# A change to a kernel

A Trainium2 kernel in raw Bass. Each change is traced through the code before it is run; then its result is given, and at the end why.

## The inputs

From the reference program:

~~~python
D_MODEL = 1024
BATCH = 1
SEQ = 1024
DEPTH = 1
SSM_WIDTH = D_MODEL // 2
SSM_GROUP = 16
SSM_GROUPS = SSM_WIDTH // SSM_GROUP
SSM_STATE = 64
SSM_CHUNK_MAX = 512
DT_MIN = 1e-3
DT_MAX = 1e-1
ATTN_HEADS = 8
HEAD_DIM = 64
ATTN_WIDTH = ATTN_HEADS * HEAD_DIM
IDX_HEADS = 8
IDX_DIM = 64
IDX_SCALE = (IDX_HEADS * IDX_DIM) ** -0.5
TOPK_MAX = 256
Q_BLOCK = 128
RMS_EPS = 1e-6
IN_WIDTHS = (
    SSM_WIDTH,
    SSM_WIDTH,
    ATTN_WIDTH,
    HEAD_DIM,
    HEAD_DIM,
    ATTN_WIDTH,
    IDX_HEADS * IDX_DIM,
    IDX_DIM,
    IDX_HEADS,
    D_MODEL,
    D_MODEL,
)
IN_COLS = sum(IN_WIDTHS)
IN_SPLITS = tuple(int(s) for s in np.cumsum(IN_WIDTHS)[:-1])
D_MIX = 2 * D_MODEL
D_ATT = D_MIX // 2
ATT_HEAD_DIM = 64
ATT_HEADS = D_ATT // ATT_HEAD_DIM
ATT_STEPS = 128
DILATIONS = (1, 4, 16)
D_SSM = D_MIX - D_ATT
SSM_HEAD_DIM = 64
SSM_HEADS = D_SSM // SSM_HEAD_DIM
SSM_GROUPS_2 = 2
SSM_STATE_2 = 128
CONV_WIDTH = 4
CHUNK = 128
NORM_EPS = 1e-5
def setup_inputs(seed=0):
    out = dict(first_inputs(seed))
    for name, value in second_inputs(seed + 1).items():
        if name != "x":
            out[name + "_2"] = value
    return out
def setup_inputs(seed=0):
    import zlib
    import numpy as np
    out = dict(_drawn_inputs(seed))
    spreads = {}
    factors = {'norm_g': 8.0,
     'b_mod': 8.0,
     'a_re': 64.0,
     'a_im': 64.0,
     'b_re': 64.0,
     'b_im': 64.0,
     'c_re': 64.0,
     'c_im': 64.0,
     'log_dt': 64.0,
     'b_glu': 50.274,
     'conv_b_2': 3.46,
     'ln_b_2': 2.676}
    for name, (base, spread) in spreads.items():
        noise = np.random.default_rng([zlib.crc32(name.encode()), seed]).standard_normal(out[name].shape)
        drawn = base * np.exp(spread * noise) if base else spread * noise
        out[name] = __import__('jax').numpy.asarray(drawn.astype(out[name].dtype))
    for name, factor in factors.items():
        out[name] = (out[name] * factor).astype(out[name].dtype)
    return out
~~~

## The kernel

This version passes the check below. Parts that the changes do not touch are left out, as marked.

~~~python
from contextlib import ExitStack
import numpy as np
import concourse.bass as bass
from concourse import mybir
F32 = mybir.dt.float32
BF16 = mybir.dt.bfloat16
ALU = mybir.AluOpType
ACT = mybir.ActivationFunctionType
AX_X = mybir.AxisListType.X
P = 128
SEQ = 1024
D = 1024
KD = D // P
NT = SEQ // P
# ... lines 15 to 19 left out
SUB = 4
# ... lines 21 to 23 left out
DH = 64
TOPK = 256
IDX_SCALE = 512.0 ** -0.5
# ... lines 27 to 31 left out
RUN = P // RES
FAR = 7 * RUN
WINDOW = FAR + 2 * P
CHUNK = 128
CONV_TILES = 12
# ... lines 37 to 63 left out
def weight_plan():
    loads = ["small", "qi", "q", "xa", "za", "ga0", "ga1", "gb0", "glu",
             "zb", "ao", "gb1", "gate0", "gate1", "bo", "out0", "out1", "xbc0", "xbc1", "xbc2", "zs0", "zs1"]
    loads += ["pair0", "woS0", "woS1"] + [f"pair{j}" for j in range(1, 8)] + ["woA0", "woA1"]
    return loads
# ... lines 69 to 75 stand in the diff
    for j in range(8):
        count[f"pair{j}"] = len(PAIR_UNITS)
    units, first = [], {}
    for name in LOADS:
        first[name] = len(units)
# ... lines 81 to 85 left out
    a = first["xbc1"]
    first = {name: u + 3 * (u >= a) for name, u in first.items()}
    first["dt"] = a
    units[a:a] = [("dt", i) for i in range(3)]
    a = first["xbc2"]
# ... lines 91 to 99 stand in the diff
SPLIT_LOADS = [n for n in LOADS if n not in WHOLE]
LOW, HIGH = 0, 1
PRODUCTS = ((LOW, HIGH), (HIGH, LOW), (HIGH, HIGH))
# ... lines 103 to 126 left out
def layer_kernel(nc, x, mods, loads, params, consts, rows, alibi, out, x2_dram, gates_dram, q_dram, sums_dram):
    ctx = ExitStack()
    with ctx:
        def sb(name, shape):
            return ctx.enter_context(nc.sbuf_tensor(name, shape, F32))
        def sem(name):
            return ctx.enter_context(nc.semaphore(name))
        W = sb("W", [P, 2, LOADW])
        hT = sb("hT", [P, KD, SEQ])
        arena = sb("arena", [P, 31744])
# ... lines 137 to 139 left out
        ps = ctx.enter_context(nc.psum_tensor("ps", [P, 8, BANK], F32))
        def area(a, n, pattern=None, **k):
            v = arena[:, a:a + n]
            return v.rearrange(pattern, **k) if pattern else v
        def par(name):
            return pk[:, PARAMS[name]]
# ... lines 146 to 163 left out
        ident, tri, ones = con("ident"), con("tri"), con("ones")
# ... lines 165 to 202 left out
        Z = area(0, 8192, "p (t d) -> p t d", t=NT)
        xs = area(8192, 8192, "p (t d) -> p t d", t=NT)
        mixS = area(8192, 8192, "p (f t) -> p f t", f=KD)
        BTf = area(16384, 2048, "p (g t) -> p g t", g=2)
        CTf = area(18432, 2048, "p (g t) -> p g t", g=2)
        Btok = area(20480, 2048, "p (t g n) -> p t g n", t=NT, g=2)
        raw = [area(22528 + 1028 * s, 1028) for s in range(2)]
        acc = [area(24584 + 1024 * s, 1024) for s in range(2)]
        cxs = [area(26632 + 1024 * s, 1024) for s in range(2)]
        decay = [area(22528 + 1024 * s, 1024, "p (h l) -> p h l", h=8) for s in range(2)]
# ... lines 213 to 223 stand in the diff
        squared = area(28288, 512)
        TB = [area(28672 + 512 * x, WINDOW) for x in range(2)]
        dist, nlog = (pk[:, PARAMS["br"].start + WINDOW * n:PARAMS["br"].start + WINDOW * (n + 1)] for n in range(2))
        res = area(0, 8192, "p (t d) -> p t d", t=NT)
# ... lines 228 to 238 left out
        ssp = little(64)
# ... lines 240 to 257 left out
        dtr, dtv, adt, cst, ecs, dte, ctot = (small_junk[:, 128 * q:128 * q + 128] for q in range(7))
# ... lines 259 to 270 left out
        s_free = sem("unit_evacuated")
# ... lines 272 to 326 left out
        s_back = [sem(f"{n}_gate_back") for n in ("first", "second")]
        s_ht2 = sem("second_hT_written")
        s_dtv = sem("dt_vector")
        s_dtw = sem("dt_weights_kept")
        s_dta = sem("dt_scalar")
        s_conv = sem("channels_convolved")
        s_silu = sem("channels_activated")
        s_ct = sem("channels_transposed")
        s_xs = sem("channels_placed")
# ... lines 336 to 349 stand in the diff
                  ("att", ("squares", "mean", "root", "inverse")))}
        s_alibi = sem("alibi_loaded")
        s_ln = [sem(f"layernorm_{w}") for w in ("var", "root", "row")]
        s_out = sem("output_stored")
        s_att = [{w: sem(f"att1_{w}") for w in ("scores", "biased", "exp", "inverse", "scaled", "transposed", "copied",
                                                "weighted", "read")},
                 {w: sem(f"att2_{w}") for w in ("scores", "biased", "exp", "inverse", "scaled", "transposed", "copied",
                                                "weighted", "read")}]
        block = ctx.enter_context(nc.Block())
        def unit_end(name):
            return max(u for u, (load, _) in enumerate(UNITS) if load == name) + 1
# ... lines 361 to 366 stand in the diff
            q = u - FIRST["ga0"]
            return q % 2, q // 2
        def sc_at(i):
# ... lines 370 to 412 left out
        def _(sp):
            def load(n):
                if n >= 2:
                    sp.wait_ge(s_unit, unit_end(LOADS[n - 2]))
                    if n == 2:
                        sp.wait_ge(s_dtw, 1)
                else:
# ... lines 420 to 428 stand in the diff
            nc.sync.dma_start(XR0[:, 4:8, :], x[512:1024].rearrange("(t p) d -> p t d", p=P)).then_inc(s_x[1], 16)
            nc.sync.dma_start(ck[:, 0:256], consts[:, 0:256]).then_inc(s_con, 16)
            for m in range(4):
# ... lines 432 to 435 left out
            for n in range(1, len(LOADS)):
                load(n)
                name = LOADS[n - 1]
                if name == "xbc2":
                    sp.wait_ge(s_cume, 1)
                    nc.sync.dma_start(sums_dram, sumsT).then_inc(s_sums, 16)
                    sp.wait_ge(s_sums, 16)
# ... lines 443 to 449 stand in the diff
                        sp.wait_ge(s_free, FIRST["q"] + i + 1)
                        at_ = (i // 2) * SEQ + (i % 2) * 512
                        nc.sync.dma_start(q_dram[:, at_:at_ + 512], q_stage[i % 2]).then_inc(s_qst[i % 2], 16)
                if name == "zb":
                    for slot in range(2):
                        sp.wait_ge(s_qst[slot], 16 * 4)
                    nc.sync.dma_start(qT1.rearrange("p f t -> p (f t)"), q_dram).then_inc(s_qback, 16)
                if name in SPILLED:
                    for u in range(FIRST[name], unit_end(name)):
                        slot, _ = spill_slot(u)
                        at_ = (4 * int(name[2]) + UNITS[u][1] // 2) * SEQ + (UNITS[u][1] % 2) * 512
                        sp.wait_ge(s_free, u + 1)
                        nc.sync.dma_start(gates_dram[int(name[1] == "b"), :, at_:at_ + 512], stage[slot])\
                            .then_inc(s_spill[slot], 16)
            for t in range(NT):
                sp.wait_ge(s_ln[2], t + 1)
                nc.sync.dma_start(out[t * P:(t + 1) * P, :], res[:, t, :]).then_inc(s_out, 16)
            sp.wait_ge(s_out, 16 * NT)
        @block.gpsimd
        def _(pool):
            chain = [0]
            def link(ins):
                chain[0] += 1
                ins.then_inc(s_g, 1)
                pool.wait_ge(s_g, chain[0])
            def mult(o, a, b):
                return nc.gpsimd.tensor_tensor(o, a, b, ALU.mult)
# ... lines 477 to 517 left out
            def turns(b):
# ... lines 519 to 525 left out
                nc.gpsimd.tensor_tensor(sinT, cosT, sinT, ALU.subtract).then_inc(s_turn, 1)
                pool.wait_ge(s_turn, b + 1)
            def gelu_low(b):
                pool.wait_ge(s_ya, b + 1)
                v = yaT[:, b, :]
                nc.gpsimd.tensor_tensor(low(v), v, high(v), ALU.subtract).then_inc(s_yalow, 1)
# ... lines 532 to 547 left out
            for c in range(8):
# ... lines 549 to 551 left out
                pool.wait_ge(s_free, FIRST["glu"] + 2 * c + 2)
                link(mult(a, a, za))
                link(mult(za, a, s))
                nc.gpsimd.tensor_tensor(low(za), za, high(za), ALU.subtract).then_inc(s_comb, 1)
# ... lines 556 to 558 left out
            for i in range(16):
                if i == 4:
                    split("gb1")
                pool.wait_ge(s_free, FIRST["ao"] + i + 1)
# ... lines 563 to 565 left out
            def gated_low(m):
                i, j = items1[m][2:]
                pool.wait_ge(s_att[0]["read"], m + 1)
                v = ybT[:, j, i * P:(i + 1) * P]
                nc.gpsimd.tensor_tensor(low(v), v, high(v), ALU.subtract).then_inc(s_yblow, 1)
# ... lines 571 to 586 left out
            for i in range(16):
                pool.wait_ge(s_free, FIRST["bo"] + i + 1)
# ... lines 589 to 597 left out
            for i in range(16):
                name, t = OUT_ORDER[i]
                pool.wait_ge(s_free, FIRST["out0"] + i + 1)
# ... lines 601 to 607 left out
            nc.gpsimd.dma_start(nlog, alibi[1]).then_inc(s_alibi, 16)
            for t in range(NT):
                pool.wait_ge(s_x2, t + 1)
# ... lines 611 to 622 stand in the diff
            split("pair1")
            def pair_done(j):
                if j:
# ... lines 626 to 629 left out
                for half in range(2):
                    pool.wait_ge(s_yg, 2 * j + half + 1)
                    v = mixA[:, j, half * 512:half * 512 + 512]
                    nc.gpsimd.tensor_tensor(low(v), v, high(v), ALU.subtract).then_inc(s_alow, 1)
# ... lines 634 to 636 left out
            for j in range(8):
                if j >= 1:
                    pair_done(j - 1)
                if j == 7:
                    pool.wait_ge(s_unit, unit_end("pair7"))
                    pool.wait_ge(s_x2st, 16 * NT)
# ... lines 643 to 653 left out
        def _(pe):
            mm = nc.tensor.matmul
            def operands(name, i):
# ... lines 657 to 683 left out
                if name in ("out0", "out1", "zs0", "zs1"):
                    src = mT if name[0] == "o" else hT
# ... lines 686 to 690 left out
                if name[:2] == "wo":
                    src = mixS if name[2] == "S" else mixA
                    return KD, [(full, lambda k: acts(src, k, i * P, P), lambda k: weights(KD, k, 0, 512))]
                return KD, [(full, lambda k: weights(KD, k, (i // 2) * P, P), lambda k: acts(hT, k, half, 512))]
            def unit(u, share=None):
# ... lines 696 to 704 left out
                if before is not None and share != 1:
                    pe.wait_ge(s_free, before + 1)
                if name == "small" and i >= 4:
                    pe.wait_ge(s_free, FIRST["small"] + 2)
# ... lines 709 to 714 left out
                if name == "sums":
                    pe.wait_ge(s_con2, 16)
                    pe.wait_ge(s_dtv, 3)
                    mm(ps[:, unit_bank(u), 0:128], tri, adt, start=True, stop=True)
                    mm(ps[:, unit_bank(u), 128:256], ones, adt, start=True, stop=True)
                    mm(ps[:, unit_bank(u), 256:384], adt, tri, start=True, stop=True).then_inc(s_unit, 1)
                    return
                if name == "dt" and i == 2:
                    pe.wait_ge(s_free, FIRST["dt"] + 2)
# ... lines 724 to 736 left out
                for (cols, lhs, rhs), span in spans:
                    for k in span:
# ... lines 739 to 745 left out
                        for a, b in PRODUCTS:
                            last = mm(o, left[:, :, a], right[:, :, b], start=(k == 0 and (a, b) == PRODUCTS[0]),
                                      stop=(k == steps - 1 and (a, b) == PRODUCTS[-1]))
                if share != 0:
                    last.then_inc(s_unit, 1)
# ... lines 751 to 769 stand in the diff
                def weigh(m, g, b0, nb):
                    i = items[m][2]
                    pe.wait_ge(sems["copied"], 2 * g + 2)
                    if b0 == 0 and m >= 1:
                        pe.wait_ge(sems["read"], m)
# ... lines 775 to 815 left out
            def window_attention(sems, items, filler):
                def scores(n):
                    j, i = items[n][3], items[n][2]
                    if i == 0:
                        pe.wait_ge(s_free, FIRST[f"pair{j}"] + 4)
# ... lines 821 to 827 left out
                    if far:
                        for r in range(RES):
                            for x in range(2):
                                at_ = i * P + RUN * r
# ... lines 832 to 835 left out
                def turn(m):
                    i, g = items[m][2], item_group[m]
                    far, near = far_keys(i), min(i + 1, 2)
                    for x in range(2):
# ... lines 840 to 843 left out
                        for back in range(near):
                            b = near_place(i, back)
                            at_ = far + (near - 1 - back) * P
# ... lines 847 to 867 left out
                def weigh(m):
# ... lines 869 to 871 left out
                        pe.wait_ge(sems["read"], m // 2)
# ... lines 873 to 882 left out
                    for c in range(0, far_turned(i), P):
                        n = min(P, far_turned(i) - c)
                        for r in range(RES):
                            for x in range(2):
                                at_ = 2 * P + c + RUN * r
# ... lines 888 to 953 left out
            pe.wait_ge(s_free, unit_end("xa"))
# ... lines 955 to 997 left out
            pe.wait_ge(s_free, unit_end("ao"))
# ... lines 999 to 1008 left out
            pe.wait_ge(s_att[0]["read"], 32)
# ... lines 1010 to 1032 left out
            unit(FIRST["xbc0"])
            unit(FIRST["xbc0"] + 1)
            turn_x2(range(8, 16))
# ... lines 1036 to 1048 stand in the diff
                if ct == 4:
                    units("dt")
                if ct == 8:
                    units("sums")
# ... lines 1053 to 1095 stand in the diff
            def next_pair(n, place):
                j, i = n // 8 + 1, n % 8
                if j < 8 and n < 64:
                    u = FIRST[f"pair{j}"]
                    unit(u + i, place)
            pe.wait_ge(s_free, unit_end("woS1"))
            window_attention(s_att[1], items2, next_pair)
            pe.wait_ge(s_att[1]["read"], 32)
# ... lines 1104 to 1110 left out
            last.then_inc(s_nrm["att"][0], 1)
# ... lines 1112 to 1117 left out
        def _(act):
            A = nc.scalar.activation
            chain = [0]
            def link(ins):
                chain[0] += 1
                ins.then_inc(s_a, 1)
                act.wait_ge(s_a, chain[0])
            def evac(u):
# ... lines 1126 to 1140 left out
                elif name == "xa":
# ... lines 1142 to 1148 left out
                    last.then_inc(s_free, 2)
# ... lines 1150 to 1222 left out
            def pair_attention(sems, items, tiles, width, extra):
                for n in range(len(items)):
                    keys = width(items[n][2])
                    for x in range(2):
                        act.wait_ge(sems["biased"], 2 * n + x + 1)
                        t = tiles["rows"][n % 2][x][:, 0:keys]
                        A(t, t, ACT.Exp, bias=mneg4[:, (n % 2) * 2 + x:(n % 2) * 2 + x + 1], scale=-1.0,
                          accum_out=den[:, (n % 2) * 2 + x:(n % 2) * 2 + x + 1]).then_inc(sems["exp"], 1)
# ... lines 1231 to 1239 left out
            for half in range(2):
# ... lines 1241 to 1243 left out
                for t in range(4):
                    last = A(square_junk[t], XR0[:, 4 * half + t, :], ACT.Square,
                             accum_out=ss[:, 4 * half + t:4 * half + t + 1])
# ... lines 1247 to 1270 left out
            for n in range(6 * HEADS1):
# ... lines 1272 to 1276 left out
                A(relu_sl[n % 2][:, 0:keys], ps[:, b:b + 2, :].rearrange("p a b -> p (a b)")[:, 0:keys], ACT.Relu,
                  scale=IDX_SCALE).then_inc(s_ixr, 1)
# ... lines 1279 to 1281 left out
            for b in range(4):
# ... lines 1283 to 1285 left out
                A(sinT, sinT, ACT.Sin, scale=SIN_SCALE).then_inc(s_trig, 1)
# ... lines 1287 to 1298 left out
                for j in range(4):
                    for s in range(SUB):
                        dst = yaT[32 * j:32 * j + 32, b, :].rearrange("p (c s) -> p s c", s=SUB)[:, s, :]
# ... lines 1302 to 1320 left out
            def x2_norm(t):
# ... lines 1322 to 1324 left out
                A(x2_junk[t % 2], XR[:, t, :], ACT.Square, accum_out=ss[:, t:t + 1]).then_inc(s_x2n[0], 1)
# ... lines 1326 to 1345 left out
            evac(FIRST["xbc0"] + 3)
            def steps():
                evacs("dt")
                act.wait_ge(s_dtv, 1)
# ... lines 1350 to 1361 stand in the diff
                if ct == 8:
                    evacs("sums")
                    act.wait_ge(s_dtv, 4)
                    A(dte, dte, ACT.Exp).then_inc(s_cume, 1)
                if ct >= 2:
                    for half in range(2):
# ... lines 1368 to 1402 stand in the diff
                j, i = n // 8 + 1, n % 8
                if j < 8:
                    u = FIRST[f"pair{j}"]
                    if place == 1:
# ... lines 1407 to 1411 left out
            act.wait_ge(s_nrm["att"][1], 1)
            A(rs, rs, ACT.Sqrt).then_inc(s_nrm["att"][2], 1)
# ... lines 1414 to 1417 left out
        def _(dve):
            chain = [0]
            V = nc.vector
            def link(ins):
                chain[0] += 1
                ins.then_inc(s_v, 1)
                dve.wait_ge(s_v, chain[0])
            def mult(o, a, b):
                return V.tensor_tensor(o, a, b, ALU.mult)
            def pair_attention(sems, items, groups, tiles, bias_of, close):
# ... lines 1428 to 1433 left out
                def closing(m):
                    dve.wait_ge(sems["weighted"], products(groups, m))
                    close(m, ps[:, 1, 0:P]).then_inc(sems["read"], 1)
# ... lines 1437 to 1459 left out
            def window_attention(sems, items, bias_of, close, extra):
# ... lines 1461 to 1476 left out
                def v_copies(n):
                    (j, what), g = V_TURNS[n], v_group[n]
                    for c in range(2):
# ... lines 1480 to 1484 left out
                        else:
                            V.tensor_copy(pair_vT[j % 2][:, c * 512:c * 512 + 512], ps[:, 6 + c, :]).then_inc(sems["copied"], 1)
                for n in range(len(items) + 2):
                    if n < len(items):
# ... lines 1489 to 1492 left out
                        for x in range(2):
                            at_ = (n % 2) * 2 + x
# ... lines 1495 to 1501 left out
                        close(n - 3, ps[:, 1, 0:2 * P]).then_inc(sems["read"], 1)
# ... lines 1503 to 1619 left out
            def counts(levels):
                for b, i in enumerate(COUNTED):
                    last = V.tensor_scalar(junk[b], sc_at(i), levels[b], None, ALU.is_ge, ALU.add,
                                           accum_out=count3[:, b:b + 1])
                    if b == 0:
                        chain[0] += 1
                        last.then_inc(s_v, 1)
                        first = chain[0]
# ... lines 1628 to 1751 left out
            dve.wait_ge(s_free, unit_end("zb"))
# ... lines 1753 to 1757 left out
            def split_out(name):
# ... lines 1759 to 1762 left out
                V.tensor_tensor(low(w), w, high(w), ALU.subtract).then_inc(s_pack, 1)
            split_out("out0")
            for i in range(16):
                dve.wait_ge(s_comb, 25 + i)
                m = mT[:, i % 8, (i // 8) * 512:(i // 8) * 512 + 512]
                V.tensor_tensor(low(m), m, high(m), ALU.subtract).then_inc(s_mlow, 1)
            dve.wait_ge(s_free, unit_end("gate1"))
# ... lines 1770 to 1782 left out
            def x2_low(some):
                for n in some:
# ... lines 1785 to 1787 left out
                    V.tensor_tensor(low(v), ps[:, 4 + n % 4, :], high(v), ALU.subtract).then_inc(s_ht2, 1)
# ... lines 1789 to 1798 left out
            def steps():
                dve.wait_ge(s_free, FIRST["dt"] + 3)
                link(V.tensor_tensor(by_chunk(dtr), by_chunk(dtr), par("dtb").unsqueeze(1).to_broadcast([P, NT, 16]),
                                     ALU.add))
                link(V.tensor_scalar(dtv, dtr, -1.0, None, ALU.mult))
                V.tensor_tensor(dtv, dtv, dtr, ALU.max).then_inc(s_dtv, 1)
                dve.wait_ge(s_dta, 1)
# ... lines 1806 to 1815 stand in the diff
                    steps()
                if ct == 8:
                    dve.wait_ge(s_cume, 1)
                    V.tensor_tensor(dte, dte, cst, ALU.subtract).then_inc(s_dtv, 1)
                dve.wait_ge(s_free, conv_ready(ct))
                if ct >= 2:
                    dve.wait_ge(s_silu, ct - 1)
                a = acc[ct % 2]
                link(V.tensor_scalar(a, raw[ct % 2][:, 0:1024], par("convw")[:, 4 * ct:4 * ct + 1], None, ALU.mult))
                for w in range(1, 4):
                    ins = V.scalar_tensor_tensor(a, raw[ct % 2][:, w:w + 1024],
                                                 par("convw")[:, 4 * ct + w:4 * ct + w + 1], a, ALU.mult, ALU.add)
                    if w < 3:
# ... lines 1829 to 1873 stand in the diff
                dve.wait_ge(s_gated, m + 1)
            def pair_gate_made(j, h):
                u = FIRST[f"pair{j}"] + PAIR_UNITS.index(("z", h))
                dve.wait_ge(s_tanh, 2 * j + h + 1)
                v = pair_gate(j)[:, h * 512:h * 512 + 512]
                V.scalar_tensor_tensor(v, v, 1.0, ps[:, unit_bank(u), :], ALU.add, ALU.mult).then_inc(s_free, 1)
# ... lines 1880 to 1883 left out
            dve.wait_ge(s_nrm["ssm"][0], 16)
            link(V.tensor_reduce(rss, ssp[:, 0:2 * NT].rearrange("p (t j) -> p t j", t=NT), AX_X, ALU.add))
            V.tensor_scalar(rss, rss, 1.0 / D, NORM_EPS, ALU.mult, ALU.add).then_inc(s_nrm["ssm"][1], 1)
            inverse_roots(rss, s_nrm["ssm"][3], (s_nrm["ssm"][2], 1))
            for n in range(16):
                dve.wait_ge(s_mixh, n + 1)
                k, half = turned(n)
# ... lines 1891 to 1898 stand in the diff
            def bias2(it, x):
                j, i = it[3], it[2]
                t = TB[x]
# ... lines 1902 to 1904 left out
            def close2(m, o):
                j, i = m // 8, m % 8
                if i == 0:
                    dve.wait_ge(s_free, unit_end(f"pair{j}"))
# ... lines 1909 to 1921 left out
            dve.wait_ge(s_nrm["att"][0], 1)
            V.tensor_scalar(rs, ps[:, 4, 0:NT], 1.0 / D, NORM_EPS, ALU.mult, ALU.add).then_inc(s_nrm["att"][1], 1)
            inverse_roots(rs, s_nrm["att"][3], (s_nrm["att"][2], 1))
            dve.wait_ge(s_nrm["att"][3], 1)
            inv = rs
            inv_ln = rss
            def row_norm(t):
                row, mean, root = res[:, t, :], row_mean[:, t, 0:1], inv_ln[:, t:t + 1]
# ... lines 1930 to 1934 left out
                V.scalar_tensor_tensor(row, row, root, lnb, ALU.mult, ALU.add).then_inc(s_ln[2], 1)
            for u in range(FIRST["woA0"], len(UNITS)):
# ... lines 1937 to 1941 left out
                V.scalar_tensor_tensor(v, ps[:, unit_bank(u), :], inv[:, t:t + 1], v, ALU.mult, ALU.add).then_inc(s_free, 1)
                dve.wait_ge(s_free, u + 1)
# ... lines 1944 to 1948 left out
def arrange(inputs):
# ... lines 1950 to 1962 left out
    q2, k2, v2, z2, zs2, xbc2, dt2 = np.split(w_in2, np.cumsum([1024, 1024, 1024, 1024, 1024, 1536]), axis=1)
    made = {
# ... lines 1965 to 1967 left out
    for n in range(6):
        made[f"mod{n}" if n < 4 else f"gate{n - 4}"] = a["w_mod"][0][:, 512 * n:512 * n + 512]
    for n in range(2):
# ... lines 1971 to 1978 stand in the diff
    for j in range(2):
        cols = slice(512 * j, 512 * j + 512)
        made[f"woA{j}"], made[f"woS{j}"] = a["w_out_2"][0][:1024, cols], a["w_out_2"][0][1024:, cols]
    loads = np.stack([tiles(made[n]) for n in LOADS])
    mods = np.stack([tiles(made[f"mod{n}"]) for n in range(4)])
    params = np.zeros((P, NPARAM), np.float32)
    def put(name, v):
        params[:, PARAMS[name]] = v
    def by_state(v):
        return v.reshape(16, 2, 64).transpose(1, 2, 0).reshape(P, 16)
    def by_feature(v):
        return v.reshape(-1, P).T
# ... lines 1991 to 1995 left out
    for n, s in (("cr", "c_re"), ("ci", "c_im")):
        put(n, a[s][0].reshape(16, 2, PG, 64).transpose(1, 3, 0, 2).reshape(P, 256))
    put("dskip", np.tile(a["d_skip"][0].reshape(16, 32).T, (4, 1)))
    put("c", by_feature(a["c"][0]))
    put("normg", by_feature(a["norm_g"][0]))
# ... lines 2001 to 2008 stand in the diff
    put("ssmg", by_feature(a["ssm_norm_g_2"][0]))
    rows = np.ascontiguousarray(np.broadcast_to(np.stack(
        [a["b_mod"][0][2048:], a["final_g"], a["ln_g_2"][0], a["ln_b_2"][0]])[:, None, :], (4, P, D)))
    r = np.arange(P)
    consts = np.zeros((P, NCONST), np.float32)
    token = RES * (r % RUN) + r // RUN
    ahead = (r[None, :] > r[:, None]).astype(np.float32)
# ... lines 2016 to 2043 left out
~~~

## The check

Each version is built for the chip and then run in the instruction-level simulator with its race detector on. The run must end, and the outputs must be finite and agree with the reference within bounds. A version can fail by a data race, a semaphore race, a deadlock, NaN or inf, wrong values, a read of memory that it has not written, or a refusal by the build. The simulator fills memory that was never written with NaN and refuses most reads of bytes that still belong to an earlier tile.

## Change 1, to the kernel above

~~~diff
--- before.py
+++ after.py
@@ -69,7 +69,11 @@
 LOADS = weight_plan()
 PAIR_UNITS = (("q", 0), ("q", 1), ("k", 0), ("k", 1), ("v", 0), ("v", 1), ("z", 0), ("z", 1))
 FIRST_HALF, SECOND_HALF = 0, 1
-BETWEEN_TURNS = tuple((i, share) for i in range(len(PAIR_UNITS)) for share in (FIRST_HALF, SECOND_HALF))
+AHEAD = 2
+EARLY_PAIR = 4
+BETWEEN_TURNS = {4 * n + 2 * share: (EARLY_PAIR + n, share) for n in range(4) for share in (FIRST_HALF, SECOND_HALF)}
+CHANNELS = (8, 10, 0, 1, 2, 3, 9, 11, 4, 5, 6, 7)
+TURNED = [p for p, ch in enumerate(CHANNELS) if ch < 10]
 OUT_ORDER = [(f"out{c}", 4 * half + t) for half in range(2) for c in range(2) for t in range(4)]
 def unit_plan():
     count = {"small": 6, "glu": 16, "ao": 16, "bo": 16, "gate0": 1, "gate1": 1}
@@ -91,9 +95,6 @@
     first = {name: u + (u >= a) for name, u in first.items()}
     first["sums"] = a
     units[a:a] = [("sums", 0)]
-    a = first["zs0"]
-    units[a:a + 16] = [(f"zs{m % 2}", m // 2) for m in range(16)]
-    first["zs1"] = a + 1
     return units, first
 UNITS, FIRST = unit_plan()
 WHOLE = {"small", "qi", "q", "gate0", "gate1"}
@@ -213,11 +214,11 @@
         xg = [area(24576 + 512 * s, 512) for s in range(2)]
         xgd = [area(25600 + 512 * s, 512) for s in range(2)]
         hst = area(26624, 1024)
-        cbm = [area(27648, 128), area(29312, 128)]
+        cbm = [area(29312, 128), area(31488, 128)]
         sums_rows = [area(29440 + 1024 * s, 1024, "p (h l) -> p h l", h=8) for s in range(2)]
-        yt = area(27776, 1024)
+        yt = area(27648, 512)
         yt2 = area(28800, 512)
-        pair_q, pair_k, pair_vT = ([area(16384 + 1024 * (3 * s + n), 1024) for s in range(2)] for n in range(3))
+        pair_q, pair_vT, pair_k = ([area(16384 + 1024 * (3 * s + n), 1024) for s in range(2)] for n in range(3))
         pair_v = [v.rearrange("p (t c) -> p t c", t=NT) for v in pair_vT]
         mixA = area(8192, 8192, "p (f t) -> p f t", f=KD)
         pair_far = [area(24576 + 1024 * s, 1024, "p (c r f) -> p c r f", c=2, r=RES) for s in range(2)]
@@ -336,14 +337,14 @@
         s_sums = sem("decay_sums_stored")
         s_rows = [sem(f"decay_rows_loaded{i}") for i in range(2)]
         s_cume = sem("decay_sums_copied")
-        s_csb = sem("decay_rows_made")
-        s_dif = sem("decay_rows_read")
+        s_csb = sem("chunk_scores_made")
+        s_cbm = sem("chunk_scores_masked")
+        s_rel = sem("decay_differences_made")
         s_xg = sem("scaled_inputs_ready")
         s_dec = sem("decays_ready")
         s_mt = sem("masked_products_ready")
         s_yd = sem("chunk_outputs_made")
         s_yo = sem("chunk_outputs_read")
-        s_st = sem("state_zeroed")
         s_gated = sem("chunks_gated")
         s_nrm = {n: [sem(f"{n}_{w}") for w in names] for n, names in
                  (("ssm", ("squares", "mean", "root", "inverse", "transposed", "placed")),
@@ -361,6 +362,10 @@
         def conv_ready(ct):
             i = {0: 2, 1: 3}.get(ct, 2 * (ct % 4) + 1)
             return FIRST[f"xbc{ct // 4}"] + i + 1
+        def turns_of(p):
+            return sum(q <= p for q in TURNED)
+        def chunk_of(m):
+            return m % NT, m // NT
         def spill_slot(u):
             if UNITS[u][0] == "gb1":
                 return 2, u - FIRST["gb1"]
@@ -420,9 +425,10 @@
                     sp.wait_ge(s_mcol, n + 1)
                 nc.sync.dma_start(W[:, n % 2, :], loads[n]).then_inc(s_w[n % 2], 16)
             def sums_row(m):
+                c, g = chunk_of(m)
                 if m >= 2:
-                    sp.wait_ge(s_dif, m - 1)
-                row = sums_dram[8 * m:8 * m + 8, :].rearrange("h l -> (h l)").unsqueeze(0).to_broadcast([P, 1024])
+                    sp.wait_ge(s_dec, m - 1)
+                row = sums_dram[16 * c + 8 * g:16 * c + 8 * g + 8, :].rearrange("h l -> (h l)").unsqueeze(0).to_broadcast([P, 1024])
                 nc.sync.dma_start(sums_rows[m % 2].rearrange("p h l -> p (h l)"), row).then_inc(s_rows[m % 2], 16)
             nc.sync.dma_start(pk[:, 0:EARLY_PARAMS], params[:, 0:EARLY_PARAMS]).then_inc(s_par, 16)
             nc.sync.dma_start(XR0[:, 0:4, :], x[0:512].rearrange("(t p) d -> p t d", p=P)).then_inc(s_x[0], 16)
@@ -443,7 +449,10 @@
                     sums_row(0)
                     sums_row(1)
                 if name == "zs0":
-                    for m in range(2, 16):
+                    for m in range(2, 7):
+                        sums_row(m)
+                if name == "zs1":
+                    for m in range(7, 16):
                         sums_row(m)
                 if name == "q":
                     for i in range(8):
@@ -611,12 +620,6 @@
                 nc.gpsimd.dma_start(x2_dram[t], XR[:, t, :]).then_inc(s_x2st, 16)
             for name in ("xbc1", "xbc2", "zs0", "zs1"):
                 split(name)
-            for m in range(16):
-                pool.wait_ge(s_dec, m + 1)
-                pool.wait_ge(s_dif, m + 1)
-                d = decay[m % 2]
-                mult(d, d, cbm[m % 2].unsqueeze(1).to_broadcast([P, 8, CHUNK])).then_inc(s_mt, 1)
-                pool.wait_ge(s_mt, m + 1)
             split("pair0")
             split("woS0")
             split("woS1")
@@ -751,19 +754,18 @@
             def units(name):
                 for u in range(FIRST[name], unit_end(name)):
                     unit(u)
-            def turn_tiles(src, rows_made, per_half, made, read, between=None):
+            def turn_tiles(src, rows_made, made, read, between):
                 for n in range(16):
                     k, half = turned(n)
-                    if k == 0:
-                        pe.wait_ge(rows_made, per_half * (half + 1))
+                    if n == 0:
+                        pe.wait_ge(rows_made, 16)
                     if n >= 4:
                         pe.wait_ge(read, n - 3)
                     for j in range(4):
                         last = nc.tensor.transpose(ps[:, 4 + n % 4, j * P:(j + 1) * P],
                                                    src[:, 4 * half + j, k * P:(k + 1) * P], ident)
                     last.then_inc(made, 1)
-                    if between is not None:
-                        between(n)
+                    between(n)
             halves = (slice(0, DH), slice(DH, P))
             def pair_attention(sems, items, groups, q_of, k_of, v_of, tiles, filler):
                 pending = []
@@ -1036,13 +1038,14 @@
             pe.wait_ge(s_ht2, 16)
             unit(FIRST["xbc0"] + 2)
             unit(FIRST["xbc0"] + 3)
-            def turn_channels(ct):
-                pe.wait_ge(s_silu, ct + 1)
-                src = cxs[ct % 2] if ct < 8 else BTf[:, ct - 8, :]
-                if ct >= 2:
-                    pe.wait_ge(s_xs, ct - 1)
+            def turn_channels(p):
+                ch, n = CHANNELS[p], turns_of(p) - 1
+                pe.wait_ge(s_silu, p + 1)
+                src = cxs[p % 2] if ch < 8 else BTf[:, ch - 8, :]
+                if n >= 2:
+                    pe.wait_ge(s_xs, n - 1)
                 for t in range(NT):
-                    last = nc.tensor.transpose(ps[:, 4 + 2 * (ct % 2) + t // 4, (t % 4) * P:(t % 4 + 1) * P],
+                    last = nc.tensor.transpose(ps[:, 4 + 2 * (n % 2) + t // 4, (t % 4) * P:(t % 4 + 1) * P],
                                                src[:, t * P:(t + 1) * P], ident)
                 last.then_inc(s_ct, 1)
             for ct in range(CONV_TILES):
@@ -1053,43 +1056,50 @@
                 if ct >= 2:
                     for half in range(2):
                         unit(FIRST[f"xbc{ct // 4}"] + 2 * (ct % 4) + half)
-                if 2 <= ct < 12:
+                if ct - 2 in TURNED:
                     turn_channels(ct - 2)
-            pe.wait_ge(s_xs, 10)
             def chunk_scores(m):
-                c, g = m // 2, m % 2
+                c, g = chunk_of(m)
                 if m:
-                    pe.wait_ge(s_dif, m)
+                    pe.wait_ge(s_cbm, m)
                 mm(ps[:, 4, 0:P], BTf[:, g, c * P:(c + 1) * P], CTf[:, g, c * P:(c + 1) * P], start=True,
                    stop=True).then_inc(s_csb, 1)
-            pe.wait_ge(s_free, FIRST["zs0"])
-            pe.wait_ge(s_silu, 12)
-            pe.wait_ge(s_st, 1)
-            pe.wait_ge(s_dtv, 4)
+            ahead = FIRST["zs0"]
+            unit(ahead)
+            turn_channels(10)
+            unit(ahead + 1)
+            turn_channels(11)
+            pe.wait_ge(s_xs, 9)
             chunk_scores(0)
-            unit(FIRST["zs0"])
+            unit(ahead + AHEAD)
+            pe.wait_ge(s_xs, 10)
             for m in range(16):
-                c, g = m // 2, m % 2
+                c, g = chunk_of(m)
                 if m + 1 < 16:
                     chunk_scores(m + 1)
-                    unit(FIRST["zs0"] + m + 1)
+                if m:
+                    unit(ahead + AHEAD + m)
                 pe.wait_ge(s_mt, m + 1)
                 pe.wait_ge(s_xg, m + 1)
                 if m:
                     pe.wait_ge(s_yo, m)
                 for h in range(8):
-                    mm(ps[:, 5, h * DH:(h + 1) * DH], decay[m % 2][:, h, :], xg[m % 2][:, h * DH:(h + 1) * DH],
-                       start=True, stop=True)
-                mm(ps[:, 6, :], CTf[:, g, c * P:(c + 1) * P], hst[:, g * 512:g * 512 + 512], start=True, stop=True)
-                mm(ps[:, 7, :], Btok[:, c, g, :], xgd[m % 2], start=True, stop=True).then_inc(s_yd, 1)
+                    last = mm(ps[:, 5, h * DH:(h + 1) * DH], decay[m % 2][:, h, :], xg[m % 2][:, h * DH:(h + 1) * DH],
+                              start=True, stop=True)
+                if c > 0:
+                    last = mm(ps[:, 6, :], CTf[:, g, c * P:(c + 1) * P], hst[:, g * 512:g * 512 + 512], start=True,
+                              stop=True)
+                if c < NT - 1:
+                    last = mm(ps[:, 7, :], Btok[:, c, g, :], xgd[m % 2], start=True, stop=True)
+                last.then_inc(s_yd, 1)
+            for u in range(ahead + AHEAD + 16, FIRST["pair0"] + EARLY_PAIR):
+                unit(u)
             pe.wait_ge(s_yo, 16)
-            def between_turns(e):
-                if e < len(BETWEEN_TURNS):
-                    i, share = BETWEEN_TURNS[e]
+            def between_turns(n):
+                if n in BETWEEN_TURNS:
+                    i, share = BETWEEN_TURNS[n]
                     unit(FIRST["pair0"] + i, share)
-            between_turns(0)
-            between_turns(1)
-            turn_tiles(Z, s_gated, 8, s_nrm["ssm"][4], s_nrm["ssm"][5], lambda n: between_turns(n + 2))
+            turn_tiles(Z, s_gated, s_nrm["ssm"][4], s_nrm["ssm"][5], between_turns)
             pe.wait_ge(s_nrm["ssm"][5], 16)
             units("woS0")
             units("woS1")
@@ -1350,12 +1360,14 @@
                 link(A(dtv, dtv, ACT.Exp, scale=-1.0))
                 A(aexp, par("alog"), ACT.Exp)
                 A(dtv, dtv, ACT.Ln, bias=1.0).then_inc(s_dta, 1)
-            def activate(ct):
-                act.wait_ge(s_conv, ct + 1)
-                if 2 <= ct < 8:
-                    act.wait_ge(s_ct, ct - 1)
-                dst = cxs[ct % 2] if ct < 8 else (BTf[:, ct - 8, :] if ct < 10 else CTf[:, ct - 10, :])
-                A(dst, acc[ct % 2], ACT.Silu, bias=par("convb")[:, ct:ct + 1]).then_inc(s_silu, 1)
+            def activate(p):
+                ch = CHANNELS[p]
+                act.wait_ge(s_conv, p + 1)
+                users = [q for q in TURNED if q < p and q % 2 == p % 2 and CHANNELS[q] < 8]
+                if ch < 8 and users:
+                    act.wait_ge(s_ct, turns_of(users[-1]))
+                dst = cxs[p % 2] if ch < 8 else (BTf[:, ch - 8, :] if ch < 10 else CTf[:, ch - 10, :])
+                A(dst, acc[p % 2], ACT.Silu, bias=par("convb")[:, p:p + 1]).then_inc(s_silu, 1)
             for ct in range(CONV_TILES):
                 if ct == 4:
                     steps()
@@ -1368,35 +1380,60 @@
                         evac(FIRST[f"xbc{ct // 4}"] + 2 * (ct % 4) + half)
                 if ct >= 1:
                     activate(ct - 1)
+            def differences(m):
+                c, g = chunk_of(m)
+                act.wait_ge(s_rows[m % 2], 16 * (m // 2 + 1))
+                for h in range(8):
+                    v = sums_rows[m % 2][:, h, :]
+                    own = cst[:, c * 16 + g * 8 + h:c * 16 + g * 8 + h + 1]
+                    last = A(v, v, ACT.Relu, bias=own, scale=-1.0)
+                last.then_inc(s_rel, 1)
+            def decays(m):
+                act.wait_ge(s_rel, m + 1)
+                if m >= 2:
+                    act.wait_ge(s_yd, m - 1)
+                A(decay[m % 2], sums_rows[m % 2], ACT.Exp, scale=-1.0).then_inc(s_dec, 1)
+            differences(0)
+            differences(1)
             activate(CONV_TILES - 1)
             act.wait_ge(s_x2st, 16 * NT)
+            evac(FIRST["zs0"])
+            act.wait_ge(s_conv, CONV_TILES)
+            decays(0)
+            decays(1)
+            evac(FIRST["zs0"] + 1)
+            differences(2)
+            evac(FIRST["zs0"] + AHEAD)
             def gated_squares(m):
+                c, g = chunk_of(m)
                 act.wait_ge(s_gated, m + 1)
                 if m:
                     act.wait_ge(s_nrm["ssm"][0], m)
-                A(squared, Z[:, m // 2, (m % 2) * 512:(m % 2) * 512 + 512], ACT.Square,
-                  accum_out=ssp[:, m:m + 1]).then_inc(s_nrm["ssm"][0], 1)
+                A(squared, Z[:, c, g * 512:g * 512 + 512], ACT.Square,
+                  accum_out=ssp[:, 2 * c + g:2 * c + g + 1]).then_inc(s_nrm["ssm"][0], 1)
             for m in range(16):
-                act.wait_ge(s_dif, m + 1)
-                A(decay[m % 2], decay[m % 2], ACT.Exp).then_inc(s_dec, 1)
-                evac(FIRST["zs0"] + m)
-                if m >= 2:
-                    gated_squares(m - 2)
-            gated_squares(14)
+                if m + 2 < 16:
+                    decays(m + 2)
+                if m + 3 < 16:
+                    differences(m + 3)
+                if m >= 1:
+                    gated_squares(m - 1)
+                if m + 1 < 16:
+                    evac(FIRST["zs0"] + AHEAD + m + 1)
+            for u in range(FIRST["zs0"] + AHEAD + 16, FIRST["pair0"] + EARLY_PAIR):
+                evac(u)
             gated_squares(15)
             act.wait_ge(s_nrm["ssm"][1], 1)
             A(rss, rss, ACT.Sqrt).then_inc(s_nrm["ssm"][2], 1)
-            def between_turns(e):
-                if e < len(BETWEEN_TURNS) and BETWEEN_TURNS[e][1] == SECOND_HALF:
-                    evac(FIRST["pair0"] + BETWEEN_TURNS[e][0])
-            between_turns(0)
-            between_turns(1)
+            def between_turns(n):
+                if n in BETWEEN_TURNS and BETWEEN_TURNS[n][1] == SECOND_HALF:
+                    evac(FIRST["pair0"] + BETWEEN_TURNS[n][0])
             for n in range(16):
                 act.wait_ge(s_nrm["ssm"][4], n + 1)
                 k, half = turned(n)
                 A(high(mixS[:, k, half * 512:half * 512 + 512]), ps[:, 4 + n % 4, :], ACT.Copy,
                   scale=par("ssmg")[:, k:k + 1]).then_inc(s_mixh, 1)
-                between_turns(n + 2)
+                between_turns(n)
             evacs("woS0")
             evacs("woS1")
             def next_pair(n, place):
@@ -1806,10 +1843,11 @@
                 link(V.scalar_tensor_tensor(dtv, dtr, 0.0, dtv, ALU.max, ALU.add))
                 link(mult(by_chunk(adt), by_chunk(dtv), aexp.unsqueeze(1).to_broadcast([P, NT, 16])))
                 V.tensor_scalar(adt, adt, -1.0, None, ALU.mult).then_inc(s_dtv, 2)
-            def place(ct):
-                dve.wait_ge(s_ct, ct + 1)
-                src = ps[:, 4 + 2 * (ct % 2):6 + 2 * (ct % 2), :].rearrange("p a (t c) -> p (a t) c", t=4)
-                dst = xs[:, :, ct * P:(ct + 1) * P] if ct < 8 else Btok[:, :, ct - 8, :]
+            def place(p):
+                ch, n = CHANNELS[p], turns_of(p) - 1
+                dve.wait_ge(s_ct, n + 1)
+                src = ps[:, 4 + 2 * (n % 2):6 + 2 * (n % 2), :].rearrange("p a (t c) -> p (a t) c", t=4)
+                dst = xs[:, :, ch * P:(ch + 1) * P] if ch < 8 else Btok[:, :, ch - 8, :]
                 V.tensor_copy(dst, src).then_inc(s_xs, 1)
             for ct in range(CONV_TILES):
                 if ct == 4:
@@ -1829,45 +1867,66 @@
                         link(ins)
                     else:
                         ins.then_inc(s_conv, 1)
-                if ct >= 2:
+                if ct - 2 in TURNED:
                     place(ct - 2)
+            place(10)
             dve.wait_ge(s_conv, CONV_TILES)
             dve.wait_ge(s_silu, CONV_TILES)
-            V.memset(hst, 0.0).then_inc(s_st, 1)
             dve.wait_ge(s_cume, 2)
             def heads(v):
                 return v.rearrange("p (h d) -> p h d", h=8)
-            def per_head(v, m, w=DH):
-                at_ = (m // 2) * 16 + (m % 2) * 8
-                return v[:, at_:at_ + 8].unsqueeze(2).to_broadcast([P, 8, w])
-            def decay_inputs(m):
-                c, g = m // 2, m % 2
-                dve.wait_ge(s_rows[m % 2], 16 * (m // 2 + 1))
+            def per_head(v, m):
+                c, g = chunk_of(m)
+                return v[:, c * 16 + g * 8:c * 16 + g * 8 + 8].unsqueeze(2).to_broadcast([P, 8, DH])
+            def masked_scores(m):
+                dve.wait_ge(s_csb, m + 1)
+                mult(cbm[m % 2], ps[:, 4, 0:P], tri).then_inc(s_cbm, 1)
+            def scaled_inputs(m):
+                c, g = chunk_of(m)
                 if m >= 2:
                     dve.wait_ge(s_yd, m - 1)
-                d = decay[m % 2]
-                link(V.tensor_tensor(d, sums_rows[m % 2], per_head(cst, m, CHUNK), ALU.subtract))
-                V.tensor_scalar(d, d, 0.0, None, ALU.min)
-                dve.wait_ge(s_csb, m + 1)
-                mult(cbm[m % 2], ps[:, 4, 0:P], tri).then_inc(s_dif, 1)
                 x_ = xs[:, c, g * 512:g * 512 + 512]
+                if c == NT - 1:
+                    mult(heads(xg[m % 2]), heads(x_), per_head(dtv, m)).then_inc(s_xg, 1)
+                    return
                 link(mult(heads(xg[m % 2]), heads(x_), per_head(dtv, m)))
                 mult(heads(xgd[m % 2]), heads(xg[m % 2]), per_head(dte, m)).then_inc(s_xg, 1)
-            decay_inputs(0)
+            def masked_products(m):
+                dve.wait_ge(s_dec, m + 1)
+                dve.wait_ge(s_cbm, m + 1)
+                d = decay[m % 2]
+                mult(d, d, cbm[m % 2].unsqueeze(1).to_broadcast([P, 8, CHUNK])).then_inc(s_mt, 1)
+            scaled_inputs(0)
+            masked_scores(0)
+            place(11)
+            masked_products(0)
             for m in range(16):
-                c, g = m // 2, m % 2
+                c, g = chunk_of(m)
                 if m + 1 < 16:
-                    decay_inputs(m + 1)
+                    masked_scores(m + 1)
+                    scaled_inputs(m + 1)
+                    masked_products(m + 1)
                 x_ = xs[:, c, g * 512:g * 512 + 512]
                 y = yt[:, 0:512]
                 link(mult(heads(yt2), heads(x_), par("dskip2")[:, g * 8:g * 8 + 8].unsqueeze(2).to_broadcast([P, 8, DH])))
                 dve.wait_ge(s_yd, m + 1)
                 H = hst[:, g * 512:g * 512 + 512]
-                mult(heads(H), heads(H), per_head(ctot, m))
-                V.tensor_tensor(yt2, yt2, ps[:, 5, :], ALU.add)
-                link(mult(heads(y), heads(ps[:, 6, :]), per_head(ecs, m)))
-                V.tensor_tensor(H, H, ps[:, 7, :], ALU.add).then_inc(s_yo, 1)
-                link(V.tensor_tensor(y, y, yt2, ALU.add))
+                if c == 0:
+                    V.tensor_tensor(y, yt2, ps[:, 5, :], ALU.add)
+                    V.tensor_copy(H, ps[:, 7, :]).then_inc(s_yo, 1)
+                    dve.wait_ge(s_yo, m + 1)
+                else:
+                    if c < NT - 1:
+                        mult(heads(H), heads(H), per_head(ctot, m))
+                    V.tensor_tensor(yt2, yt2, ps[:, 5, :], ALU.add)
+                    y_made = mult(heads(y), heads(ps[:, 6, :]), per_head(ecs, m))
+                    if c < NT - 1:
+                        link(y_made)
+                        V.tensor_tensor(H, H, ps[:, 7, :], ALU.add).then_inc(s_yo, 1)
+                    else:
+                        y_made.then_inc(s_yo, 1)
+                        dve.wait_ge(s_yo, m + 1)
+                    link(V.tensor_tensor(y, y, yt2, ALU.add))
                 dve.wait_ge(s_free, FIRST["zs0"] + m + 1)
                 z_ = Z[:, c, g * 512:g * 512 + 512]
                 mult(z_, z_, y).then_inc(s_gated, 1)
@@ -1891,8 +1950,8 @@
                 v = mixS[:, k, half * 512:half * 512 + 512]
                 V.scalar_tensor_tensor(low(v), ps[:, 4 + n % 4, :], par("ssmg")[:, k:k + 1], high(v),
                                        ALU.mult, ALU.subtract).then_inc(s_nrm["ssm"][5], 1)
-                if n + 2 < len(BETWEEN_TURNS):
-                    i, share = BETWEEN_TURNS[n + 2]
+                if n in BETWEEN_TURNS:
+                    i, share = BETWEEN_TURNS[n]
                     if PAIR_UNITS[i][0] == "z" and share == SECOND_HALF:
                         pair_gate_made(0, PAIR_UNITS[i][1])
             dve.wait_ge(s_alibi, 32)
@@ -1971,8 +2030,9 @@
         cols = slice(512 * n, 512 * n + 512)
         made[f"ga{n}"], made[f"gb{n}"] = at["ga"][:, cols], at["gb"][:, cols]
         made[f"out{n}"], made[f"zs{n}"] = a["w_out"][0][:, cols], zs2[:, cols]
+    order = np.concatenate([np.arange(P * ch, P * ch + P) for ch in CHANNELS])
     for n in range(3):
-        made[f"xbc{n}"] = xbc2[:, 512 * n:512 * n + 512]
+        made[f"xbc{n}"] = xbc2[:, order[512 * n:512 * n + 512]]
     for j in range(8):
         cols = slice(128 * j, 128 * j + 128)
         made[f"pair{j}"] = np.concatenate([q2[:, cols], k2[:, cols], v2[:, cols], z2[:, cols]], axis=1)
@@ -2001,8 +2061,8 @@
     put("bshift", by_feature(a["b_mod"][0][:1024]))
     put("bscale", by_feature(a["b_mod"][0][1024:2048]))
     put("bglu", by_feature(a["b_glu"][0]))
-    put("convw", a["conv_w_2"][0].T.reshape(12, P, 4).transpose(1, 0, 2).reshape(P, 48))
-    put("convb", by_feature(a["conv_b_2"][0]))
+    put("convw", a["conv_w_2"][0].T[order].reshape(12, P, 4).transpose(1, 0, 2).reshape(P, 48))
+    put("convb", by_feature(a["conv_b_2"][0][order]))
     for n, s in (("dtb", "dt_bias_2"), ("alog", "a_log_2"), ("dskip2", "d_skip_2")):
         put(n, np.broadcast_to(a[s][0], (P, 16)))
     put("attg", by_feature(a["att_norm_g_2"][0]))
~~~

### Trace

1. The hunks, in order.
   - Constants: `BETWEEN_TURNS` becomes a dict; `AHEAD`, `EARLY_PAIR`, `CHANNELS` and `TURNED` are new.
   - `unit_plan`: the zs interleaving goes, so zs0 then zs1.
   - Arena: `cbm` moves to 29312 and 31488, `yt` to 27648 (512), and `pair_k`/`pair_vT` swap places.
   - Semaphores: `s_csb` renamed, `s_cbm` and `s_rel` in, `s_dif` and `s_st` out; helpers `turns_of`, `chunk_of`.
   - SP: rows wait on `s_dec`, are indexed by (c, g), and are issued 2..6 and 7..15.
   - Pool: the decay-times-mask loop goes.
   - PE: `turn_tiles`, channel turns and the chunk loop, banks 4 to 7.
   - ACT: `activate`, `differences`, `decays`, early pair0 evacuations.
   - DVE: `place`, masks, products, special first and last chunks.
   - `arrange`: xbc columns, convw and convb permuted.

2. Permutation. `order` lists 128 columns per entry of `CHANNELS`, and it permutes the weights, taps and bias alike. Position p therefore convolves channel `CHANNELS[p]`, with `convb[:, p:p+1]`. Destinations use ch: 0..7 `cxs`, 8..9 `BTf`, 10..11 `CTf`. Consistent.

3. Turn counts. `TURNED` is 0,2,3,4,5,6,8,9,10,11, ten entries, with `turns_of` 1..10. Does each `cxs` slot wait for its last reader?
   - p=4 waits for `s_ct` 2 (turn of p=2); p=8 for 4 (p=4); p=10 for 7 (p=8); p=11 for 8 (p=9).
   - PE turns p=8 at ct=10 and p=9 at ct=11, so neither wait is circular.
   - Banks follow n: n=8 uses 4,5 after `s_xs` 7; n=9 uses 6,7 after `s_xs` 8. The two previous users of each pair have been placed by then.

4. `BTf` and `Btok` are now written at the start of the convolutions. ACT's `activate(0)` follows `evac(FIRST["xbc0"] + 3)`, and PE issued that unit after `pe.wait_ge(s_ht2, 16)`, so the second norm has finished. Outstanding stores read `XR`, whose placement is left out; ACT's `s_x2st` wait stands before the Z writes. No printed reader of 16384..22528 remains.

5. First scaled input. `scaled_inputs(0)` now precedes the wait on `s_csb` and reads xs chunk 0, channels 0..3. The Trainium skill says that a Vector read after write is not safe by issue order alone. Is there a wait? `place(10)` waits for `s_ct` 9, and PE's turn 10 waited for `s_xs` 7. Channels 0..3 are placed by counts 2..5. Closed. Group 1 is read from m=8, long after PE's `pe.wait_ge(s_xs, 10)`.

6. Arena overlaps.
   - `decay` (22528..24576) lies over `raw`; ACT waits for `s_conv` 12 before `decays(0)`.
   - `xg`/`xgd` (24576..26624) lie over raw's tail and `acc`; DVE waits for `s_conv` and `s_silu` 12.
   - `hst` 26624 lies over `cxs[0]`, whose last turn is count 9, awaited by `place(10)`.
   - `yt` 27648..28160 lies over `cxs[1]`, whose last turn is count 10, awaited by `place(11)` before the loop.
   - `squared` 28288..28800, `yt2` 28800..29312, `cbm[0]` ..29440, `sums_rows` ..31488 and `cbm[1]` ..31616 are disjoint and within 31744. Any other use of 31488 is in left-out lines.

7. Decay arithmetic. `A(v, v, ACT.Relu, bias=own, scale=-1.0)` gives max(own − row, 0); `Exp` with scale −1 gives exp(min(row − own, 0)), the old value. `cst` is ready because the row DMA follows `s_cume`, and `s_rows` carries that to ACT. The 3-D shapes agree. `decays` waits for `s_rel`, so Exp does not read a Relu in flight.
   Rows: 16c+8g equals the old 8m order. Row m overwrites its slot after `s_dec` m−1, which is `decays(m-2)`. At most one row per semaphore is in flight.

8. Chunk handshakes.
   - m=0: `masked_scores(0)` needs `s_csb` 1, which PE issues after `s_xs` 9 (`place(10)`), not 10, so `place(11)` after it does not block. PE then waits for `s_xs` 10, which frees banks 6 and 7.
   - Bank 4: `chunk_scores(m)` waits for `s_cbm` m.
   - Banks 5..7: PE waits for `s_yo` m.
   - `decay` slot: `decays(m)` waits for `s_yd` m−1.
   - `cbm` slot reuse at m+2 follows DVE's `s_yd` wait of the preceding iteration.

9. Is uninitialised `hst` or bank 6 read?
   - At c=0 PE skips bank 6, and DVE writes H by `V.tensor_copy(H, ps[:, 7, :])`. This happens for g=0 at m=0 and g=1 at m=8.
   - m=1: PE reads H after `s_yo` 1, and DVE multiplies H after its own `s_yo` wait.
   - In the middle, `link(y_made)` separates the H multiply from the add.
   - At c=7 neither bank 7 nor `xgd` is used; `s_yd`, `s_xg` and `s_yo` each still rise once per m, and y is awaited through `s_yo`. Closed.

10. Deadlock near row 7. SP issues row 7 after `load(pair0)`, which awaits `unit_end("zs0")`, unit ahead+7, issued by PE at m=5. ACT blocks on row 7 in its m=4 trip, after `decays(6)` and after evacuating ahead+6.
    - PE m=5 needs `s_cbm` 6, DVE's m=4 start. That needs DVE m=3 finished (`s_yd` 4, zs unit 3 evacuated) and `chunk_scores(5)` from PE m=4. PE m=4 needs `s_mt` 5 from `decays(4)`, ACT m=2. All are available.
    - First trips: `decays(2)` needs `s_yd` 1, whose inputs come from `decays(0)` and `chunk_scores(0)`; row 2 needs `s_dec` 1. No cycle.
    - Row 15 needs `s_dec` 14, ACT m=11, and is used in ACT m=12.

11. Units. PE issues ahead, +1, +2, then +3..+17 in m=1..15, then +18 and +19; ACT evacuates the same sequence. Since pair0 starts at ahead+16, q0 and q1 run at m=14 and 15, and k0 and k1 afterwards.
    - q goes to 16384..17408, the old `BTf` group 0; k to 18432..19456, `CTf` group 0. PE's last reads of those were at m=7. Group 1, at 17408 and 19456, is untouched.
    - pair0's weights load after zs0 ends, and Pool reaches `split("pair0")` without the removed loop. The zs evacuation body and `unit_bank` are left out; names and indices in UNITS stay (zs{g}, c), and DVE waits for unit ahead+m for the same (c, g).

12. Tail. `turn_tiles` waits for all 16 gated chunks. Between turns, n=0,2 give v0, 4,6 v1, 8,10 z0, 12,14 z1; ACT evacuates at 2,6,10,14 and DVE makes the gates at 10 and 14. `s_free` therefore rises in unit order. `ssp` column 2c+g matches its view. Pool's removed waits leave no printed reader of `s_dif` or `s_st`.

13. No fault found. The riskiest new access is `scaled_inputs(0)`'s early read of xs, closed by `s_ct` 9 resting on `s_xs` 7; next is the early pair0 evacuation over `BTf`/`CTf`, closed by PE order. Residual risk sits in left-out lines (`cbm[1]`'s bytes, zs evacuation). The forecast is a pass.

Verdict before the run: it passes the check (chance of passing: 82 in 100).

### Result

The version passed the check. It also gave the right result on a Trainium2 chip.

## Why change 1 passed

A near version failed with a data race:

~~~text
RaceCondition: Single-core race (core 0)
READ(arena) without proper synchronization with prior op WRITE(arena) which is DVE instruction #1243, but this READ is only synchronized with DVE instructions through #1242.
Prior Instruction I-15916 : DVE TensorTensor wait:S[chunk_outputs_made]>=1 out=[dt.float32@arena_set+27648:[[31744, 128], [1, 512]]] in=[dt.float32@arena_set+28800:[[31744, 128], [1, 512]], dt.float32@ps_set+2560:[[4096, 128], [1, 512]]] op=AluOpType.add 
[cut]
~~~

From that version to this one:

~~~diff
--- before.py
+++ after.py
@@ -1915,4 +1915,5 @@
                     V.tensor_tensor(y, yt2, ps[:, 5, :], ALU.add)
                     V.tensor_copy(H, ps[:, 7, :]).then_inc(s_yo, 1)
+                    dve.wait_ge(s_yo, m + 1)
                 else:
                     if c < NT - 1:
@@ -1926,5 +1927,5 @@
                         y_made.then_inc(s_yo, 1)
                         dve.wait_ge(s_yo, m + 1)
-                    V.tensor_tensor(y, y, yt2, ALU.add)
+                    link(V.tensor_tensor(y, y, yt2, ALU.add))
                 dve.wait_ge(s_free, FIRST["zs0"] + m + 1)
                 z_ = Z[:, c, g * 512:g * 512 + 512]
~~~

The easiest place to break was the Vector engine's own `y`. At c=0, `V.tensor_tensor(y, yt2, ps[:, 5, :], ALU.add)` carries no increment, and `mult(z_, z_, y)` soon reads it. The wait between them on `s_free` concerns the zs unit and does not cover that add.

The near version's message shows this. The prior write goes to arena 27648, which is `yt`, from 28800 (`yt2`) and PSUM offset 2560 (bank 5). Its wait `chunk_outputs_made>=1` means m=0. The reader is cut off; likely it is `mult(z_, z_, y)`, ordered only through #1242 while the write is #1243.

Here `dve.wait_ge(s_yo, m + 1)` follows the copy that increments `s_yo`, a later instruction on the same queue, so it covers the add too. For other chunks the last write of `y` is `link(V.tensor_tensor(y, y, yt2, ALU.add))`, whose `s_v` wait does the same work; that race was not run separately.

The deciding rule comes from the message, and the Trainium skill's VectorE page agrees that the DRAIN does not make a same-engine read after write safe. The stale reads measured there were between consecutive instructions, and one intervening Vector instruction removed them; here the copy of H stands between, so it is the race detector that asks for the semaphore.

The other new risks are closed too: at c=0 PE neither reads `hst` nor writes bank 6, and pair0's early q and k land on `BTf` and `CTf` group 0 after their last use.

The trace in hindsight. The forecast was right. Step 9 decided most: it closed the skipped bank 6, the copied H and the `link(y_made)` order. It used the c=0 `s_yo` wait only for H and spoke of `y` being awaited through `s_yo` for c=7. It did not test the c=0 read of `y` by `mult(z_, z_, y)`, where the near version failed, nor the link on the last add, which the message does not concern. Step 5 had already stated the deciding rule, but for `xs`.

Steps 4, 6 and 11 leaned on left-out lines: other readers, other uses of 31488, and the zs evacuation. Step 7's readiness of `cst` also rests on the left-out sums evacuation. The run shows no fault from these in the simulator, and the chip result was right as well.

To carry over. When a Vector chain is split into branches for first, middle and last chunks, check in each branch that the last write of every value has a semaphore wait before the next Vector instruction reads it. A wait on another engine's evacuation does not serve unless that evacuation was itself ordered, directly or through other waits, after the write's completion.
